# A change to a kernel

A Trainium2 kernel in raw Bass. Each change is traced through the code before it is run; then its result is given, and at the end why.

## The inputs

From the reference program:

~~~python
D_MODEL = 1024
BATCH = 1
SEQ = 2048
DEPTH = 1
D_MIX = D_MODEL
D_POOL = D_MIX // 2
POOL_WINDOWS = (2, 4, 8, 16)
N_POOL_GROUPS = len(POOL_WINDOWS)
POOL_GROUP = D_POOL // N_POOL_GROUPS
D_CONV = D_MIX - D_POOL
CONV_WIDTH = 3
D_PROJ = D_POOL + 3 * D_CONV
N_EXPERTS = 16
N_EXPERT_GROUPS = 4
EXPERTS_PER_GROUP = N_EXPERTS // N_EXPERT_GROUPS
TOP_K = 2
D_EXPERT = D_MODEL // 2
EXPERT_BLOCK = 128
ALPHA = float((2 * DEPTH) ** 0.25)
BETA = float((8 * DEPTH) ** -0.25)
LN_EPS = 1e-5
kernel_name = "hybrid_pool_conv_grouped_moe_deepnorm"
_drawn_inputs = setup_inputs
def setup_inputs(seed: int = 0) -> dict:
    key = jax.random.key(seed)
    ks = jax.random.split(key, 20)
    f32 = jnp.float32
    nrm = lambda k, shape: jax.random.normal(k, shape, f32)
    return {
        "x": nrm(ks[0], (BATCH, SEQ, D_MODEL)),
        "ln_in_g": 1.0 + 0.02 * nrm(ks[1], (D_MODEL,)),
        "ln_in_b": 0.02 * nrm(ks[2], (D_MODEL,)),
        "w_in": nrm(ks[3], (DEPTH, D_MODEL, D_PROJ)) * D_MODEL ** -0.5,
        "pool_w": nrm(ks[4], (DEPTH, N_POOL_GROUPS, POOL_GROUP, POOL_GROUP)) * POOL_GROUP ** -0.5,
        "pool_scale": 1.0 + 0.1 * nrm(ks[5], (DEPTH, D_POOL)),
        "conv_w": nrm(ks[6], (DEPTH, CONV_WIDTH, D_CONV)) * CONV_WIDTH ** -0.5,
        "conv_b": 0.02 * nrm(ks[7], (DEPTH, D_CONV)),
        "w_out": nrm(ks[8], (DEPTH, D_MIX, D_MODEL)) * (D_MIX ** -0.5 * BETA),
        "ln1_g": 1.0 + 0.02 * nrm(ks[9], (DEPTH, D_MODEL)),
        "ln1_b": 0.02 * nrm(ks[10], (DEPTH, D_MODEL)),
        "w_router": nrm(ks[11], (D_MODEL, N_EXPERTS)) * D_MODEL ** -0.5,
        "router_bias": 0.01 * nrm(ks[12], (N_EXPERTS,)),
        "exp_w1": nrm(ks[13], (DEPTH, N_EXPERTS, D_MODEL, D_EXPERT)) * D_MODEL ** -0.5,
        "exp_w3": nrm(ks[14], (DEPTH, N_EXPERTS, D_MODEL, D_EXPERT)) * D_MODEL ** -0.5,
        "exp_w2": nrm(ks[15], (DEPTH, N_EXPERTS, D_EXPERT, D_MODEL)) * (D_EXPERT ** -0.5 * BETA),
        "ln2_g": 1.0 + 0.02 * nrm(ks[16], (DEPTH, D_MODEL)),
        "ln2_b": 0.02 * nrm(ks[17], (DEPTH, D_MODEL)),
    }
def setup_inputs(seed=0):
    import zlib
    import numpy as np
    out = dict(_drawn_inputs(seed))
    spreads = {}
    factors = {}
    for name, (base, spread) in spreads.items():
        noise = np.random.default_rng([zlib.crc32(name.encode()), seed]).standard_normal(out[name].shape)
        drawn = base * np.exp(spread * noise) if base else spread * noise
        out[name] = __import__('jax').numpy.asarray(drawn.astype(out[name].dtype))
    for name, factor in factors.items():
        out[name] = (out[name] * factor).astype(out[name].dtype)
    return out
~~~

## The kernel

This version passes the check below. Parts that the changes do not touch are left out, as marked.

~~~python
from contextlib import ExitStack
import numpy as np
import concourse.bass as bass
import concourse.mybir as mybir
F32 = mybir.dt.float32
F32R = mybir.dt.float32r
I32 = mybir.dt.int32
U32 = mybir.dt.uint32
ACT = mybir.ActivationFunctionType
ALU = mybir.AluOpType
AX = mybir.AxisListType
P = 128
SEQ = 2048
D = 1024
KT = D // P
CHUNK = 512
NCH = SEQ // CHUNK
TPC = CHUNK // P
NT = SEQ // P
WINDOWS = (2, 4, 8, 16)
NG = len(WINDOWS)
HIST = 16
CONV_W = 3
NE = 16
NEG = 4
EPG = NE // NEG
DE = 512
FT = DE // P
ALPHA = float(2.0 ** 0.25)
EPS = 1e-5
UNIT = 2048
RING = 8
RING1 = 4
CU = 12
EU = 6
MU = NCH * CU
NB = 48
NBP = NB + 1
HOT_T = NT // 2
LAST = 4096.0
BIG = 1.0e30
DVE_PER_CHUNK = 62
ALIGN = 128
PHASE = 512
class Chain:
    def __init__(self, eng, sem):
        self.eng, self.sem, self.n, self.turn, self.per = eng, sem, 0, None, 0
    def mark(self, ins):
        ins.then_inc(self.sem, 1)
        self.n += 1
        return self.n if self.turn is None else self.turn * self.per + self.n
    def need(self, value):
        self.eng.wait_ge(self.sem, value)
    def link(self, ins):
        self.need(self.mark(ins))
    def enter(self, turn, per):
        self.turn, self.per, self.at = turn, per, self.n
    def leave(self, turns):
        assert self.n - self.at == self.per, (self.n - self.at, self.per)
        self.turn, self.n = None, self.at + turns * self.per
def carry(eng, sem):
    eng.sem_inc(sem, 1)
def build(nc, x, ln_in_g, ln_in_b, w_in, pool_w, pool_scale, conv_w, conv_b, w_out, ln1_g, ln1_b,
          w_router, router_bias, exp_w1, exp_w3, exp_w2, ln2_g, ln2_b, out):
    h0_dram = nc.dram_tensor("h0_scratch", (SEQ, D), F32).ap()
    h1_dram = nc.dram_tensor("h1_scratch", (SEQ, D), F32).ap()
    sum_dram = nc.dram_tensor("sum_scratch", (SEQ, D), F32).ap()
# ... lines 68 to 73 left out
    with ExitStack() as ctx:
        def sb(name, shape, dt=F32):
            return ctx.enter_context(nc.sbuf_tensor(name, shape, dt))
        def sem(name):
            return ctx.enter_context(nc.semaphore(name))
        def aligned(name, to):
            gap = (to - (nc.sbuf_base + 31) // 32 * 32) % PHASE
            if gap:
                sb(name, [P, gap // 4])
# ... lines 83 to 95 left out
        table = sb("table", [P, 2, NBP], I32)
        nblocks = sb("nblocks", [P, 3], I32)
        half = sb("half", [P, 1])
        ARENA = 15488
# ... lines 100 to 102 left out
        LOW = ARENA - (EU - 2) * UNIT
        class Place:
            def __init__(self, at=arena_at, end=arena_at + 4 * LOW):
                self.at, self.end = at, end
            def __call__(self, name, shape, dt=F32):
                size = 4 * int(np.prod(shape[1:]))
                step = ALIGN if size >= 512 else 32
                self.at = (self.at + step - 1) // step * step
                t = nc.alloc_sbuf_tensor_at(name, shape, dt, offset=self.at)
                self.at += 4 * int(np.prod(shape[1:]))
                assert self.at <= self.end, (name, self.at - self.end)
                return t
# ... lines 115 to 143 left out
        NTE = [P, NT, NE]
# ... lines 145 to 211 left out
        def staged(j):
            return stage[:, j:j + 1, :] if j < 2 else stage_x[:, (j - 1) % 4:(j - 1) % 4 + 1, :]
# ... lines 214 to 218 left out
        acc = [ctx.enter_context(nc.psum_tensor(f"acc{i}", [P, 512], F32)) for i in range(4)]
        aux = ctx.enter_context(nc.psum_tensor("aux", [P, 512], F32))
        tp = [ctx.enter_context(nc.psum_tensor(f"tp{i}", [P, 4, P], F32)) for i in range(2)]
        logits = ctx.enter_context(nc.psum_tensor("logits", [P, 512], F32))
# ... lines 223 to 268 left out
        s_pool_c = sem("pool_chain")
        s_dve_past = sem("dve_past")
        s_pool_past = sem("pool_past")
        s_act_past = sem("act_past")
# ... lines 273 to 289 left out
        s_w2 = sem("w2_used")
# ... lines 291 to 306 left out
        s_fr = sem("final_rstd")
        s_fm = sem("final_scaled")
        s_fn = sem("final_normed")
        s_fo = sem("final_rows")
        s_store = sem("stored")
        block = ctx.enter_context(nc.Block())
        def bc(ap, n=P):
            return ap.rearrange("(a d) -> a d", a=1).to_broadcast([n, ap.shape[0]])
        N_CONST = 7
        @block.sync
        def _(sp):
            def load_mixer(j):
                if j < 8:
                    s0 = 2 if j % 2 == 0 else 0
                    dst = stage[:, j % 2, :].rearrange("p (k s c) -> p k s c", k=KT, s=2)
                    for i in range(2):
                        sp.dma_start(dst[:, :, i], w_in_v[:, :, s0 + i, j // 2, :]).then_inc(s_stage[j % 2], 16)
                else:
                    n, b = divmod(j - 8, 2)
                    dst = stage[:, j % 2, :].rearrange("p (a r c) -> p a r c", a=2, r=2)
                    for i in range(2):
                        sp.dma_start(dst[:, i], w_out_v[:, b, n, i]).then_inc(s_stage[j % 2], 16)
            def x_first(t):
                sp.dma_start(hres[:, t, :], x_rows[t * P:(t + 1) * P, :]).then_inc(s_x0[t], 16)
            x_first(0)
            sp.dma_start(g_in[:], bc(ln_in_g)).then_inc(s_gin, 16)
            sp.dma_start(b_in[:], bc(ln_in_b)).then_inc(s_gin, 16)
            x_first(1)
            for j in range(CU):
                if j >= 2:
                    sp.wait_ge(s_lo, j - 1)
                load_mixer(j)
                if j < 2:
                    x_first(j + 2)
            with sp.Fori(1, NCH) as c:
                for j in range(CU):
                    sp.wait_ge(s_lo, c * CU + j - 1)
                    load_mixer(j)
            def load_expert(ex, j):
                v = (w1_v, w3_v, w2_v)[j // 2]
                kts = v.shape[3] // 2
                src = v[ex // NEG, ex % NEG, :, (j % 2) * kts:(j % 2 + 1) * kts, :]
                dst = staged(j)[:, 0, :].rearrange("p (k c) -> p k c", k=kts)
                sp.dma_start(dst, src).then_inc(s_stage[j], 16)
            for j in (0, 1, 4, 2, 3, 5):
                if j < 2:
                    sp.wait_ge(s_lo, MU - 1 + j)
                elif j == 4:
                    sp.wait_ge(s_mix, 2 * NCH * NG)
                    sp.wait_ge(s_pmhi, NCH * NG)
                elif j == 5:
                    sp.wait_ge(s_log, NT)
                load_expert(0, j)
            for ex in range(1, NE):
                for j in range(EU):
                    sp.wait_ge(s_elo[j // 2], (ex - 1) * 2 + j % 2 + 1)
                    load_expert(ex, j)
        @block.tensor
        def _(pe):
            def three(dst, w_hi, w_lo, x_hi, x_lo, start, stop):
                nc.tensor.matmul(dst, w_hi, x_hi, start=start, stop=False)
                nc.tensor.matmul(dst, w_hi, x_lo, start=False, stop=False)
                return nc.tensor.matmul(dst, w_lo, x_hi, start=False, stop=stop)
            def unit_cols(slot, lo, n):
                return [a[:, slot, lo:lo + n] for a in (ring_hi, ring_lo)]
            def section(slot, which, bank, cols=slice(0, CHUNK)):
                for k in range(KT):
                    w = unit_cols(slot, (2 * k + which) * P, P)
                    mm = three(acc[bank][:, cols], *w, ht_v[0][:, k, cols], ht_v[1][:, k, cols], k == 0, k == KT - 1)
                return mm
# ... lines 377 to 389 left out
            def transpose_tile(rows, sem_out, banks=tp):
                for b in range(2):
                    for q in range(4):
                        k = 4 * b + q
                        mm = nc.tensor.transpose(banks[b][:, q, :], rows[:, k * P:(k + 1) * P], ident[:])
                    mm.then_inc(sem_out, 1)
            def tr_tile(c, t):
                pe.wait_ge(s_h, c * TPC + t + 1)
                if not (isinstance(c, int) and c == 0 and t < 2):
                    pe.wait_ge(s_trlo, (c * TPC + t) * 2)
                if t == 0 and not (isinstance(c, int) and c <= 1):
                    pe.wait_ge(s_h1tc, (c - 1) * TPC * 2)
                transpose_tile(hres[:, t, :] if isinstance(c, int) and c == 0 else hrow[:, t % 2, :], s_tr,
                               first_banks[t] if isinstance(c, int) and c == 0 else tp)
            def pool_map(c, g):
                if isinstance(c, int) and c == 0 and g == 0:
                    pe.wait_ge(s_pw, 2)
                    pe.wait_ge(s_const, 16 * N_CONST)
                pe.wait_ge(s_polo, c * NG + g + 1)
                if not (isinstance(c, int) and c == 0 and g == 0):
                    pe.wait_ge(s_mix, (c * NG + g) * 2)
                three(aux[:], pw_hi[:, g, :], pw_lo[:, g, :], mix_v[0][:, g, :], mix_v[1][:, g, :], True, True)\
                    .then_inc(s_pm, 1)
            def h1_tile(c, t):
                pe.wait_ge(s_h1, c * TPC + t + 1)
                if t >= 1:
                    pe.wait_ge(s_h1tc, (c * TPC + t) * 2)
                transpose_tile(hres[:, t, :], s_h1t)
            def route_tile(c, t):
                pe.wait_ge(s_h1tc, (c * TPC + t + 1) * 2)
                tile = (c * TPC + t)
                dst = logits[:, bass.ds(tile * NE, NE)]
                for k in range(KT):
                    mm = nc.tensor.matmul(dst, h1t[:, k, :], wr[:, k, :], start=(k == 0), stop=(k == KT - 1))
                mm.then_inc(s_log, 1)
            LAST = NCH - 1
# ... lines 426 to 486 left out
            for t in range(2):
                tr_tile(0, t)
            chunk(0, True, False)
            with pe.Fori(1, NCH - 1) as c:
                chunk(c, False, False)
            chunk(LAST, False, True)
            def h1_last(t):
                pe.wait_ge(s_h1, LAST * TPC + t + 1)
# ... lines 495 to 503 left out
            def route_last(t):
                pe.wait_ge(s_h1tc, (LAST * TPC + t + 1) * 2)
                tile = LAST * TPC + t
                for k in range(KT):
                    mm = nc.tensor.matmul(logits[:, tile * NE:(tile + 1) * NE], (h1t, h1t_b)[t % 2][:, k, :], wr[:, k, :],
                                          start=(k == 0), stop=(k == KT - 1))
                mm.then_inc(s_log, 1)
# ... lines 511 to 528 left out
            def x_tile(b):
                pe.wait_ge(s_gat, b * 16 + 16)
                if not (isinstance(b, int) and b == 0):
                    pe.wait_ge(s_xtlo, b * 2)
                transpose_tile(xg[:], s_xt)
            def up(e_of, which, used):
                for h in range(2):
                    pe.wait_ge(s_elo[which], e_of * 2 + h + 1)
                    for q in range(4):
                        k = 4 * h + q
                        xs = unit_cols(2 * which + h, q * 512, 512)
                        mm = three(acc[which][:], xt_hi[:, k, :], xt_lo[:, k, :], *xs,
                                   k == 0, k == KT - 1)
                mm.then_inc(used, 1)
            def down(e_of):
                for h in range(2):
                    pe.wait_ge(s_elo[2], e_of * 2 + h + 1)
                    for q in range(2):
                        k = 2 * h + q
                        for n in range(2):
                            xs = unit_cols(4 + h, q * 1024 + n * 512, 512)
                            mm = three(acc[2 + n][:], ht_hi[:, k, :], ht_lo[:, k, :], *xs,
                                       k == 0, k == FT - 1)
                mm.then_inc(s_w2, 1)
            def hid_tile(b):
                pe.wait_ge(s_hid, b + 1)
                if not (isinstance(b, int) and b == 0):
                    pe.wait_ge(s_htlo, b)
                for q in range(FT):
                    mm = nc.tensor.transpose(aux[:, q * P:(q + 1) * P], hid[:, q * P:(q + 1) * P], ident[:])
                mm.then_inc(s_htr, 1)
            pe.wait_ge(s_tab, 1)
            nb = pe.value_load(nblocks[0:1, 0:1], min_val=NE, max_val=NB)
            pe.sem_inc(s_w2, 1)
            x_tile(0)
# ... lines 564 to 567 left out
            hid_tile(0)
            with pe.Fori(1, nb) as b:
                e_of = pe.value_load(table[0:1, 0, bass.ds(b, 1)], min_val=0, max_val=NE - 1)
                pe.wait_ge(s_xtlo, b * 2 + 2)
                pe.wait_ge(s_silu, b)
# ... lines 573 to 575 left out
                x_tile(b + 1)
                pe_of = pe.value_load(table[0:1, 0, bass.ds(b - 1, 1)], min_val=0, max_val=NE - 1)
                pe.wait_ge(s_htlo, b)
                pe.wait_ge(s_y, b)
                down(pe_of)
                hid_tile(b)
            pe.wait_ge(s_htlo, nb)
            pe.wait_ge(s_y, nb)
            down(NE - 1)
        @block.scalar
        def _(act):
            def split_hi(slot_in, landed, slot):
                act.wait_ge(s_stage[slot_in], landed)
                nc.scalar.copy(ring_hi[:, slot:slot + 1, :], staged(slot_in)).then_inc(s_hi, 1)
            def split_hi_expert(ex, j):
                act.wait_ge(s_stage[j], (ex + 1) * 16 + (MU // 2 * 32 if j < 2 else 0))
                nc.scalar.copy(ring_hi[:, j:j + 1, :], staged(j)).then_inc(s_ehi[j // 2], 1)
            def unit_ahead(c, j, last):
# ... lines 594 to 597 left out
                landed = (c * (CU // 2) + (ja // 2) + 1) * 32
                if not (isinstance(c, int) and c == 0 and j == 0):
                    if j == 0:
                        act.wait_ge(s_out, c * 2 * TPC)
# ... lines 602 to 609 left out
            def tr_hi(c, t):
                for b in range(2):
                    act.wait_ge(s_tr, (c * TPC + t) * 2 + b + 1)
                    bank = first_banks[t] if isinstance(c, int) and c == 0 else tp
                    nc.scalar.copy(ht_v[0][:, 4 * b:4 * b + 4, t * P:(t + 1) * P], bank[b][:]).then_inc(s_trhi, 1)
            def pool_mix_hi(c, g):
                act.wait_ge(s_pm, c * NG + g + 1)
                nc.scalar.activation(mix_v[0][:, g, :], aux[:], ACT.Copy, scale=ps[:, g:g + 1]).then_inc(s_pmhi, 1)
            def conv_mix_hi(c, g):
                act.wait_ge(s_cv, c * NG + g + 1)
                nc.scalar.copy(mix_v[0][:, NG + g, :], cacc[:]).then_inc(s_cvhi, 1)
            def h1t_copy(c, t):
                for b in range(2):
                    act.wait_ge(s_h1t, (c * TPC + t) * 2 + b + 1)
                    nc.scalar.copy(h1t[:, 4 * b:4 * b + 4, :], tp[b][:]).then_inc(s_h1tc, 1)
            def alpha_h1(c, t):
                act.wait_ge(s_h1out[t], c * 16 + 16)
                act.wait_ge(s_h1t, (c * TPC + t + 1) * 2)
                nc.scalar.mul(hres[:, t, :], hres[:, t, :], ALPHA).then_inc(s_ah, 1)
                act.wait_ge(s_ah, c * TPC + t + 1)
                act.dma_start(sum_dram[bass.ds((c * TPC + t) * P, P), :], hres[:, t, :]).then_inc(s_ahout[t], 16)
            def res_load(c, t):
                act.wait_ge(s_ahout[t], c * 16)
                act.wait_ge(s_h0out[t], c * 16)
                act.dma_start(hres[:, t, :], h0_dram[bass.ds((c * TPC + t) * P, P), :]).then_inc(s_hres[t], 16)
            def load_consts():
                with nc.allow_non_contiguous_dma(reason="small vectors by channel"):
                    act.dma_start(cw[:], conv_w[0].rearrange("w (g p) -> p w g", p=P)).then_inc(s_const, 16)
                    act.dma_start(cb[:], conv_b[0].rearrange("(g p) -> p g", p=P)).then_inc(s_const, 16)
                    act.dma_start(ps[:], pool_scale[0].rearrange("(g p) -> p g", p=P)).then_inc(s_const, 16)
                act.dma_start(pw_raw, pool_w[0].rearrange("g c d -> c g d")).then_inc(s_const, 16)
                act.dma_start(wr[:], w_router.rearrange("(k p) e -> p k e", p=P)).then_inc(s_const, 16)
                act.dma_start(g_1[:], bc(ln1_g[0])).then_inc(s_const, 16)
                act.dma_start(b_1[:], bc(ln1_b[0])).then_inc(s_const, 16)
# ... lines 644 to 657 left out
                        res_load(c, j - 5)
                    if j < 8 and j % 2 == 0:
                        if g > 0:
                            conv_mix_hi(c, g - 1)
                        if not (first and g == 0):
                            act.wait_ge(s_cv, c * NG + g)
                        act.wait_ge(s_sec[1], c * NG + g + 1)
                        nc.scalar.copy(zext[:, 2:], acc[1][:]).then_inc(s_free[1], 1)
                    if j < 8 and j % 2 == 1:
                        if g > 0:
                            pool_mix_hi(c, g - 1)
                        act.wait_ge(s_z, c * NG + g + 1)
                        if not (first and g == 0):
                            act.wait_ge(s_mix, (c * NG + g) * 2 - 1)
                        nc.scalar.activation(cacc[:], zext[:, 2:], ACT.Identity, scale=cw[:, 2, g:g + 1],
                                             bias=cb[:, g:g + 1]).then_inc(s_zt, 1)
                        act.wait_ge(s_sec[2], c * NG + g + 1)
                        if not (first and g == 0):
                            act.wait_ge(s_pool, c * NG + g)
                        nc.scalar.copy(vext[:, HIST:], acc[2][:]).then_inc(s_free[2], 1)
                        act.wait_ge(s_pool, c * NG + g + 1)
                        nc.scalar.copy(mix_v[0][:, g, :], sum_a[:, HIST:]).then_inc(s_pohi, 1)
                    if last and j == 9:
                        act.wait_ge(s_used, c * 2 + 1)
                        split_hi_expert(0, 0)
                    if last and j == 10:
                        act.wait_ge(s_out, c * 2 * TPC + TPC)
                        split_hi_expert(0, 1)
                        act.wait_ge(s_sec[3], NCH * NG)
                        split_hi_expert(0, 4)
                    if j == 8:
                        conv_mix_hi(c, 3)
                        if not last:
                            tr_hi(c + 1, 0)
                    if 9 <= j and not last:
                        tr_hi(c + 1, j - 8)
            for t in range(TPC):
                tr_hi(0, t)
                if t < 2:
                    split_hi(t, 32, t)
                if t == 1:
                    load_consts()
            split_hi(0, 64, 2)
            chunk(0, True, False)
            with act.Fori(1, NCH - 1) as c:
                chunk(c, False, False)
            chunk(NCH - 1, False, True)
            act.wait_ge(s_out, NCH * 2 * TPC)
            for t in range(TPC):
                if t >= 2:
                    split_hi_expert(0, t)
                for b in range(2):
                    act.wait_ge(s_h1t, ((NCH - 1) * TPC + t) * 2 + b + 1)
                    if t >= 2:
                        act.wait_ge(s_log, (NCH - 1) * TPC + t - 1)
                    nc.scalar.copy((h1t, h1t_b)[t % 2][:, 4 * b:4 * b + 4, :], last_banks[t % 2][b][:])\
                        .then_inc(s_h1tc, 1)
            alpha_h1(NCH - 1, 0)
            act.wait_ge(s_ex, 1)
            nc.scalar.activation(prob[:], t_a[:], ACT.Exp).then_inc(s_exd, 1)
            for t in range(1, TPC):
                alpha_h1(NCH - 1, t)
            split_hi_expert(0, EU - 1)
            act.wait_ge(s_tab, 1)
            nb = act.value_load(nblocks[0:1, 0:1], min_val=NE, max_val=NB)
            def x_hi(b):
                for h in range(2):
                    act.wait_ge(s_xt, b * 2 + h + 1)
                    nc.scalar.copy(xt_hi[:, 4 * h:4 * h + 4, :], tp[h][:]).then_inc(s_xthi, 1)
            def hid_hi(b):
                act.wait_ge(s_htr, b + 1)
                nc.scalar.copy(ht_hi[:], aux[:].rearrange("p (k t) -> p k t", t=P)).then_inc(s_hthi, 1)
            def silu(b):
                act.wait_ge(s_w1, b + 1)
                if not (isinstance(b, int) and b == 0):
                    act.wait_ge(s_hid, b)
                nc.scalar.activation(act_a[:], acc[0][:], ACT.Silu).then_inc(s_silu, 1)
            def final_scale(b):
                act.wait_ge(s_fr, b + 1)
                act.wait_ge(s_fm, b + 1)
                nc.scalar.mul(nrow[:], nrow[:], frstd[:]).then_inc(s_fn, 1)
            def units_hi(ex, w):
                for j in (2 * w, 2 * w + 1):
                    split_hi_expert(ex, j)
            def turn(b, first):
                e_of = act.value_load(table[0:1, 0, bass.ds(b, 1)], min_val=0, max_val=NE - 1)
                ends = act.value_load(table[0:1, 1, bass.ds(b, 1)], min_val=0, max_val=1)
                if not first:
                    ended = act.value_load(table[0:1, 1, bass.ds(b - 1, 1)], min_val=0, max_val=1)
                    hid_hi(b - 1)
                if not (isinstance(b, int) and b < 2):
                    final_scale(b - 2)
                silu(b)
                with act.If(ends > 0):
                    units_hi(e_of + 1, 0)
                act.wait_ge(s_w3, b + 1)
                x_hi(b + 1)
                with act.If(ends > 0):
                    units_hi(e_of + 1, 1)
                if not first:
                    act.wait_ge(s_w2, b + 1)
                    carry(act, s_act_past)
                    with act.If(ended > 0):
                        units_hi(e_of, 2)
            x_hi(0)
            act.wait_ge(s_plist, 1)
            act.dma_start(g_2[:], bc(ln2_g[0])).then_inc(s_fg, 16)
            act.dma_start(b_2[:], bc(ln2_b[0])).then_inc(s_fg, 16)
            turn(0, True)
            turn(1, False)
            with act.Fori(2, nb) as b:
                turn(b, False)
            hid_hi(nb - 1)
            final_scale(act.value_load(nblocks[0:1, 2:3], min_val=NE - 2, max_val=NB - 2))
            final_scale(act.value_load(nblocks[0:1, 1:2], min_val=NE - 1, max_val=NB - 1))
        @block.vector
        def _(dve):
            ch = Chain(dve, s_dve)
            V = nc.vector
            def split_lo(slot_in, count, slot):
                dve.wait_ge(s_hi, count)
                hi, lo = (a[:, slot:slot + 1, :] for a in (ring_hi, ring_lo))
                V.tensor_tensor(lo, staged(slot_in), hi.bitcast(F32), ALU.subtract).then_inc(s_lo, 1)
            def unit_ahead(c, j, last):
                ja = j + RING1 - 1
                if ja >= CU and last:
                    return
                split_lo(ja % 2, c * CU + ja + 1, ja % RING1)
            def norm_stats(rows):
                V.bn_stats(stats[:, 0, :], rows[:, 0:512])
                ch.link(V.bn_stats(stats[:, 1, :], rows[:, 512:1024]))
                carry(dve, s_dve_past)
                ch.link(V.bn_aggr(mv[:], stats[:].rearrange("p a b -> p (a b)")))
                V.tensor_scalar(vareps[:], mv[:, 1:2], EPS, None, ALU.add).then_inc(s_ve, 1)
            def norm_rows(n, rows, g, b, done):
                ch.link(V.scalar_tensor_tensor(out=rows, in0=rows, scalar=mv[:, 0:1], in1=g, op0=ALU.subtract, op1=ALU.mult))
                dve.wait_ge(s_rstd, n + 1)
                V.scalar_tensor_tensor(out=rows, in0=rows, scalar=rstd[:], in1=b, op0=ALU.mult, op1=ALU.add).then_inc(done, 1)
            def ln_h(c, t, n):
                if isinstance(c, int) and c == 0:
                    rows = hres[:, t, :]
                    dve.wait_ge(s_x0[t], 16)
                else:
                    rows = hrow[:, t % 2, :]
                    dve.wait_ge(s_x[t % 2], ((c - 1) * 2 + t // 2 + 1) * 16)
                norm_stats(rows)
                if isinstance(c, int) and c == 0 and t == 0:
                    dve.wait_ge(s_gin, 32)
                if isinstance(c, int) and c == 0 and t == 2:
                    tr_lo(0, 1)
                norm_rows(n, rows, g_in[:], b_in[:], s_h)
            def ln_h1(c, t, n):
                rows = hres[:, t, :]
                dve.wait_ge(s_res, c * 2 * TPC + TPC + t + 1)
                norm_stats(rows)
                norm_rows(n, rows, g_1[:], b_1[:], s_h1)
            def tr_lo(c, t):
                for b in range(2):
                    dve.wait_ge(s_trhi, (c * TPC + t) * 2 + b + 1)
                    cols = (slice(None), slice(4 * b, 4 * b + 4), slice(t * P, (t + 1) * P))
                    bank = first_banks[t] if isinstance(c, int) and c == 0 else tp
                    V.tensor_tensor(ht_v[1][cols], bank[b][:], ht_v[0][cols].bitcast(F32), ALU.subtract)\
                        .then_inc(s_trlo, 1)
            def z_rows(c, g):
                dve.wait_ge(s_sec[0], c * NG + g + 1)
                dve.wait_ge(s_free[1], c * NG + g + 1)
                ch.mark(V.tensor_copy(zext[:, 0:2], zhist[:, g, :]))
                V.tensor_tensor(zext[:, 2:], zext[:, 2:], acc[0][:], ALU.mult).then_inc(s_z, 1)
                dve.wait_ge(s_z, c * NG + g + 1)
                V.tensor_copy(zhist[:, g, :], zext[:, CHUNK:]).then_inc(s_free[0], 1)
            def pool_rows(c, g):
                w = WINDOWS[g]
                n = HIST + CHUNK
                dve.wait_ge(s_free[2], c * NG + g + 1)
                if not (isinstance(c, int) and c == 0 and g == 0):
                    dve.wait_ge(s_pohi, c * NG + g)
                ch.link(V.tensor_copy(vext[:, 0:HIST], vhist[:, g, :]))
                src, k = vext, 1
                bufs = [sum_b, sum_a]
                levels = w.bit_length() - 1
                if levels % 2 == 0:
                    bufs = bufs[::-1]
                for i in range(levels):
                    dst = bufs[i % 2]
                    lo = 2 * k - 1
                    ch.link(V.tensor_tensor(dst[:, lo:n], src[:, lo:n], src[:, lo - k:n - k], ALU.add))
# ... lines 844 to 849 left out
            def conv_rows(c, g):
                dve.wait_ge(s_zt, c * NG + g + 1)
                ch.link(V.scalar_tensor_tensor(out=cacc[:], in0=zext[:, 1:1 + CHUNK], scalar=cw[:, 1, g:g + 1],
                                               in1=cacc[:], op0=ALU.mult, op1=ALU.add))
                ch.link(V.scalar_tensor_tensor(out=cacc[:], in0=zext[:, 0:CHUNK], scalar=cw[:, 0, g:g + 1],
                                               in1=cacc[:], op0=ALU.mult, op1=ALU.add))
            def pooled_split(c, g):
                dve.wait_ge(s_pohi, c * NG + g + 1)
                V.tensor_tensor(mix_v[1][:, g, :], sum_a[:, HIST:], mix_v[0][:, g, :].bitcast(F32),
                                ALU.subtract).then_inc(s_polo, 1)
            def gate_rows(c, g):
                dve.wait_ge(s_sec[3], c * NG + g + 1)
                V.tensor_tensor(cacc[:], cacc[:], acc[3][:], ALU.mult).then_inc(s_cv, 1)
            def conv_lo(c, g):
                dve.wait_ge(s_cvhi, c * NG + g + 1)
                V.tensor_tensor(mix_v[1][:, NG + g, :], cacc[:], mix_v[0][:, NG + g, :].bitcast(F32),
                                ALU.subtract).then_inc(s_mix, 1)
            def pool_mix_lo(c, g):
                dve.wait_ge(s_pmhi, c * NG + g + 1)
                V.scalar_tensor_tensor(out=mix_v[1][:, g, :], in0=aux[:], scalar=ps[:, g:g + 1],
                                       in1=mix_v[0][:, g, :].bitcast(F32), op0=ALU.mult,
                                       op1=ALU.subtract).then_inc(s_mix, 1)
            def residual(c, n, t):
                if n == 0:
                    if isinstance(c, int) and c == 0:
                        dve.wait_ge(s_h, t + 1)
                    else:
                        dve.wait_ge(s_hres[t], c * 16)
                dve.wait_ge(s_out, c * 2 * TPC + n * TPC + t + 1)
                cols = hres[:, t, n * 512:(n + 1) * 512]
                V.scalar_tensor_tensor(out=cols, in0=cols, scalar=ALPHA, in1=acc[t][:], op0=ALU.mult,
                                       op1=ALU.add).then_inc(s_res, 1)
            def first_expert_lo(j):
                dve.wait_ge(s_ehi[j // 2], j % 2 + 1)
                V.tensor_tensor(ring_lo[:, j:j + 1, :], staged(j), ring_hi[:, j:j + 1, :].bitcast(F32),
                                ALU.subtract).then_inc(s_elo[j // 2], 1)
            def chunk(c, first, last):
                n = [TPC if first else (c - 1) * 8 + 2 * TPC]
                def nth():
                    n[0] = n[0] + 1
                    return n[0] - 1
# ... lines 891 to 961 left out
            ch.link(V.reciprocal(edge[:], edge[:]))
            chunk(0, True, False)
            with dve.Fori(1, NCH - 1) as c:
                ch.enter(c - 1, DVE_PER_CHUNK)
                chunk(c, False, False)
                ch.leave(NCH - 2)
            chunk(NCH - 1, False, True)
            first_expert_lo(2)
            first_expert_lo(3)
# ... lines 971 to 978 left out
            def over_e(a):
                return a[:].unsqueeze(2).to_broadcast(NTE)
            def tt(out, a, b, op):
                ch.link(V.tensor_tensor(out, a, b, op))
            def red(out, a, op):
                ch.link(V.tensor_reduce(out, a, AX.X, op))
# ... lines 985 to 1004 left out
            def first_hot(vals, shape, top, eq, hot, iota_ap, far):
                over = lambda a: a[:].unsqueeze(2).to_broadcast(shape)
                red(top[:], vals, ALU.max)
                tt(eq, vals, over(top), ALU.is_equal)
                ch.link(V.scalar_tensor_tensor(out=eq, in0=eq, scalar=-far, in1=iota_ap, op0=ALU.mult, op1=ALU.add))
                red(top[:], eq, ALU.min)
                tt(hot, eq, over(top), ALU.is_equal)
# ... lines 1012 to 1026 left out
            red(row_a[:], t_c[:], ALU.add)
            red(row_b[:], t_d[:], ALU.add)
            tt(row_c[:], row_a[:], row_b[:], ALU.add)
            ch.link(V.reciprocal(row_c[:], row_c[:]))
            tt(gates[:, 0, :], row_a[:], row_c[:], ALU.mult)
            tt(gates[:, 1, :], row_b[:], row_c[:], ALU.mult)
            dve.wait_ge(s_pre, 1)
            before, count = (acc[i][:, 0:NT * NE].rearrange("p (t e) -> p t e", e=NE) for i in range(2))
            ch.link(V.tensor_copy(by_e[:], count.rearrange("p t e -> p e t")))
            ch.link(V.tensor_tensor_scan(*(a[:].rearrange("p e t -> p (e t)") for a in (sums, carries, by_e)), 0.0,
                                         ALU.mult, ALU.add))
            upto = sums[:].rearrange("p e t -> p t e")
            ch.mark(V.tensor_copy(cnt[:], sums[:, :, NT - 1]))
            tt(t_a[:], upto, by_e[:].rearrange("p e t -> p t e"), ALU.subtract)
            tt(t_a[:], t_a[:], before, ALU.add)
            tt(over[:], cnt[:].unsqueeze(2).to_broadcast([P, NE, NE]),
               iota_k[:].unsqueeze(1).to_broadcast([P, NE, NE]), ALU.is_gt)
            red(nblk[:], over[:], ALU.add)
            ch.link(V.tensor_scalar(nblk[:], nblk[:], 1.0, None, ALU.max))
            ch.link(V.tensor_tensor_scan(end[:], ones[:, 0:NE], nblk[:], 0.0, ALU.mult, ALU.add))
            tt(start[:], end[:], nblk[:], ALU.subtract)
            ch.link(V.tensor_scalar(cnt[:], start[:], float(P), None, ALU.mult))
            tt(t_a[:], t_a[:], cnt[:].unsqueeze(1).to_broadcast(NTE), ALU.add)
            tt(t_b[:], t_a[:], oh1[:], ALU.mult)
            tt(t_c[:], t_a[:], oh2[:], ALU.mult)
            red(slot_f[:, 0, :], t_b[:], ALU.add)
            red(slot_f[:, 1, :], t_c[:], ALU.add)
            ch.link(V.tensor_copy(slot_i[:], slot_f[:]))
            ch.link(V.tensor_scalar(blk_i[:], slot_i[:], 7, None, ALU.logical_shift_right))
            ch.link(V.tensor_scalar(rem_i[:], slot_i[:], P - 1, None, ALU.bitwise_and))
            ch.link(V.tensor_copy(blk_f[:], blk_i[:]))
            ch.link(V.tensor_copy(rem_f[:], rem_i[:]))
            for t in range(TPC):
                dve.wait_ge(s_ahout[t], 16 * NCH)
            HOTB, HOTR = [P, NT, NBP], [P, HOT_T, P]
            for k in range(2):
                def per_tile(a, shape):
                    return a.unsqueeze(2).to_broadcast(shape)
                tt(eq_b, iota_b[:, 0:NBP].unsqueeze(1).to_broadcast(HOTB), per_tile(blk_f[:, k, :], HOTB), ALU.is_equal)
                V.tensor_tensor(hot_b[:, k, :, 0, :], eq_b, per_tile(dest[:, k, :], HOTB), ALU.mult)
                ch.mark(V.tensor_tensor(hot_b[:, k, :, 1, :], eq_b, per_tile(gates[:, k, :], HOTB), ALU.mult))
                for i in range(NT // HOT_T):
                    ts = slice(i * HOT_T, (i + 1) * HOT_T)
                    V.tensor_tensor(hot_r[:, k, ts, :], iota_p[:].unsqueeze(1).to_broadcast(HOTR),
                                    per_tile(rem_f[:, k, ts], HOTR), ALU.is_equal).then_inc(s_hot, 1)
                ch.need(ch.n)
            B3 = [P, NBP + 1, NE]
            tt(tb_a[:], end[:].unsqueeze(1).to_broadcast(B3), iota_b[:].unsqueeze(2).to_broadcast(B3), ALU.is_le)
            red(f_e[:], tb_a[:], ALU.add)
            ch.link(V.tensor_scalar(f_e[:], f_e[:], float(NE - 1), None, ALU.min))
            ch.mark(V.tensor_copy(table[:, 0, :], f_e[:, 0:NBP]))
            tt(f_next[:], f_e[:, 0:NBP], f_e[:, 1:], ALU.not_equal)
            ch.link(V.tensor_copy(table[:, 1, :], f_next[:]))
            first_expert_lo(EU - 1)
            dve.wait_ge(s_lst, 1)
            v = acc[2][:, 0:NBP]
            ch.link(V.tensor_scalar(f_t[:], v, LAST - 1.0, None, ALU.add))
            ch.link(V.tensor_scalar(token[:].bitcast(I32), f_t[:], int(LAST) - 1, None, ALU.bitwise_and))
            ch.link(V.tensor_copy(gate[:], acc[2][:, NBP:2 * NBP]))
            ch.link(V.tensor_copy(nblocks[:, 0:1], end[:, NE - 1:NE]))
            ch.link(V.tensor_scalar(nblocks[:, 1:2], end[:, NE - 1:NE], -1.0, None, ALU.add))
            V.tensor_scalar(nblocks[:, 2:3], end[:, NE - 1:NE], -2.0, None, ALU.add).then_inc(s_tab, 1)
            V.tensor_scalar(put_last[:].bitcast(I32), f_t[:], 2 * int(LAST) - 1, None, ALU.bitwise_and)
            ch.link(V.tensor_scalar(f_u[:], v, 2 * LAST - 1.0, None, ALU.add))
            V.tensor_scalar(put_first[:].bitcast(I32), f_u[:], 2 * int(LAST) - 1, None, ALU.bitwise_and).then_inc(s_plist, 1)
            dve.wait_ge(s_tab, 1)
            nb = dve.value_load(nblocks[0:1, 0:1], min_val=NE, max_val=NB)
            def x_lo(b):
                for h in range(2):
                    dve.wait_ge(s_xthi, b * 2 + h + 1)
                    V.tensor_tensor(xt_lo[:, 4 * h:4 * h + 4, :], tp[h][:], xt_hi[:, 4 * h:4 * h + 4, :].bitcast(F32),
                                    ALU.subtract).then_inc(s_xtlo, 1)
            def hid_rows(b):
                dve.wait_ge(s_silu, b + 1)
                dve.wait_ge(s_w3, b + 1)
                if not (isinstance(b, int) and b == 0):
                    dve.wait_ge(s_htr, b)
                col = gate[:, bass.ds(b, 1)]
                V.scalar_tensor_tensor(out=hid[:], in0=act_a[:], scalar=col, in1=acc[1][:], op0=ALU.mult,
                                       op1=ALU.mult).then_inc(s_hid, 1)
            def hid_lo(b):
                dve.wait_ge(s_hthi, b + 1)
                V.tensor_tensor(ht_lo[:], aux[:].rearrange("p (k t) -> p k t", t=P), ht_hi[:].bitcast(F32),
                                ALU.subtract).then_inc(s_htlo, 1)
            def units_lo(ex, w):
                for h in range(2):
                    j = 2 * w + h
                    dve.wait_ge(s_ehi[w], ex * 2 + h + 1)
                    V.tensor_tensor(ring_lo[:, j:j + 1, :], staged(j), ring_hi[:, j:j + 1, :].bitcast(F32),
                                    ALU.subtract).then_inc(s_elo[w], 1)
            def final_rows(b):
                at0 = isinstance(b, int) and b == 0
                dve.wait_ge(s_sgat, b * 16 + 16)
                if not at0:
                    dve.wait_ge(s_put, b * 16)
                dve.wait_ge(s_w2, b + 2)
                for n in range(2):
                    cols = slice(n * 512, (n + 1) * 512)
                    ins = V.tensor_tensor(rrow[:, cols], srow[:, cols], acc[2 + n][:], ALU.add)
                ins.then_inc(s_y, 1)
                dve.wait_ge(s_y, b + 2)
                V.bn_stats(fstats[:, 0, :], rrow[:, 0:512])
                V.bn_stats(fstats[:, 1, :], rrow[:, 512:1024]).then_inc(s_fst, 1)
                dve.wait_ge(s_fst, b * 2 + 1)
                carry(dve, s_dve_past)
                V.bn_aggr(fmv[:], fstats[:].rearrange("p a b -> p (a b)")).then_inc(s_fst, 1)
                if not at0:
                    dve.wait_ge(s_fr, b)
                dve.wait_ge(s_fst, b * 2 + 2)
                V.tensor_scalar(fve[:], fmv[:, 1:2], EPS, None, ALU.add).then_inc(s_fve, 1)
                if at0:
                    dve.wait_ge(s_fg, 32)
                else:
                    dve.wait_ge(s_store, b * 16)
                V.scalar_tensor_tensor(out=nrow[:], in0=rrow[:], scalar=fmv[:, 0:1], in1=g_2[:],
                                       op0=ALU.subtract, op1=ALU.mult).then_inc(s_fm, 1)
            def turn(b, first):
                e_of = dve.value_load(table[0:1, 0, bass.ds(b, 1)], min_val=0, max_val=NE - 1)
                ends = dve.value_load(table[0:1, 1, bass.ds(b, 1)], min_val=0, max_val=1)
                if not first:
                    ended = dve.value_load(table[0:1, 1, bass.ds(b - 1, 1)], min_val=0, max_val=1)
                    hid_lo(b - 1)
                with dve.If(ends > 0):
                    units_lo(e_of + 1, 0)
                hid_rows(b)
                x_lo(b + 1)
                with dve.If(ends > 0):
                    units_lo(e_of + 1, 1)
                if not first:
                    final_rows(b - 1)
                    with dve.If(ended > 0):
                        units_lo(e_of, 2)
            x_lo(0)
            dve.wait_ge(s_elo[2], 2)
            turn(0, True)
            turn(1, False)
            with dve.Fori(2, nb) as b:
                turn(b, False)
            hid_lo(nb - 1)
            final_rows(dve.value_load(nblocks[0:1, 1:2], min_val=NE - 1, max_val=NB - 1))
        @block.gpsimd
        def _(pool):
            G = nc.gpsimd
            ch = Chain(pool, s_pool_c)
            ch.link(G.memset(half[:], -0.5))
            ch.link(G.memset(ident[:], 0.0))
            G.affine_select(out=ident[:], in_=ident[:], compare_op=ALU.not_equal, fill=1.0, base=0,
                            pattern=[[-1, P]], channel_multiplier=1).then_inc(s_cset, 1)
            G.memset(vhist[:], 0.0)
            G.memset(zhist[:], 0.0)
            G.iota(edge[:], pattern=[[0, NG], [1, HIST]], base=1, channel_multiplier=0,
                   allow_small_or_imprecise_dtypes=True).then_inc(s_cset, 1)
            def inv_root(n):
                pool.wait_ge(s_ve, n + 1)
                G.tensor_tensor(rstd[:], vareps[:], half[:], ALU.pow).then_inc(s_rstd, 1)
            def tile_rows(c, t):
                return bass.ds((c * TPC + t) * P, P)
            def h_norm(c, t, n):
                inv_root(n)
                pool.wait_ge(s_h, c * TPC + t + 1)
                carry(pool, s_pool_past)
                pool.dma_start(h0_dram[tile_rows(c, t), :], hrow[:, t % 2, :]).then_inc(s_h0out[t], 16)
            def x_load(c, t):
                if t >= 2:
                    pool.wait_ge(s_tr, (c * TPC + t - 1) * 2)
                    pool.wait_ge(s_h0out[t - 2], c * 16)
                elif not (isinstance(c, int) and c == 1):
                    pool.wait_ge(s_tr, (c * TPC + t - 1) * 2)
                    pool.wait_ge(s_h0out[t + 2], (c - 1) * 16)
                carry(pool, s_pool_past)
                pool.dma_start(hrow[:, t % 2, :], x_rows[tile_rows(c, t), :]).then_inc(s_x[t % 2], 16)
            def h1_norm(c, t, n):
                inv_root(n)
                pool.wait_ge(s_h1, c * TPC + t + 1)
                carry(pool, s_pool_past)
                pool.dma_start(h1_dram[tile_rows(c, t), :], hres[:, t, :]).then_inc(s_h1out[t], 16)
            def chunk(c, first, last):
                n = TPC if first else (c - 1) * 8 + 2 * TPC
                if not last:
                    x_load(c + 1, 0)
                    x_load(c + 1, 1)
                if not first:
                    for t in range(TPC):
                        h1_norm(c - 1, t, n)
                        n = n + 1
                if not last:
                    h_norm(c + 1, 0, n)
                    h_norm(c + 1, 1, n + 1)
                    x_load(c + 1, 2)
                    x_load(c + 1, 3)
                    h_norm(c + 1, 2, n + 2)
                    h_norm(c + 1, 3, n + 3)
            for t in range(TPC):
                inv_root(t)
            chunk(0, True, False)
            with pool.Fori(1, NCH - 1) as c:
                chunk(c, False, False)
            chunk(NCH - 1, False, True)
            for t in range(TPC):
                h1_norm(NCH - 1, t, 8 * NCH - TPC + t)
            pool.wait_ge(s_out, NCH * 2 * TPC)
            pool.dma_start(bias_bc[:], bc(router_bias)).then_inc(s_rin, 16)
            G.iota(iota_e[:], pattern=[[1, NE]], base=0, channel_multiplier=0, allow_small_or_imprecise_dtypes=True)
            G.iota(iota_k[:], pattern=[[P, NE]], base=0, channel_multiplier=0, allow_small_or_imprecise_dtypes=True)
            a = ch.mark(G.memset(upper[:], 1.0))
            G.memset(ones[:], 1.0).then_inc(s_rset, 1)
            ch.need(a)
            G.affine_select(out=upper[:], in_=upper[:], compare_op=ALU.is_gt, fill=0.0, base=0,
                            pattern=[[1, P]], channel_multiplier=-1).then_inc(s_rset, 1)
            G.iota(iota_p[:], pattern=[[1, P]], base=0, channel_multiplier=0, allow_small_or_imprecise_dtypes=True)
            G.iota(iota_b[:], pattern=[[1, NBP + 1]], base=0, channel_multiplier=0,
                   allow_small_or_imprecise_dtypes=True).then_inc(s_rset, 1)
            G.iota(carries[:], pattern=[[0, NE], [1, NT]], base=0, channel_multiplier=0,
                   allow_small_or_imprecise_dtypes=True).then_inc(s_rset, 1)
            pool.wait_ge(s_rset, 4)
            G.tensor_scalar(carries[:], carries[:], 1.0, None, ALU.min).then_inc(s_rset, 1)
            G.iota(dest[:], pattern=[[int(LAST), 2], [P, NT]], base=1, channel_multiplier=1,
                   allow_small_or_imprecise_dtypes=True).then_inc(s_rset, 1)
            pool.wait_ge(s_lst, 1)
            G.memset(xg[:], 0.0).then_inc(s_zero, 1)
            pool.wait_ge(s_tab, 1)
            nb = pool.value_load(nblocks[0:1, 0:1], min_val=NE, max_val=NB)
            def gather(b):
                G.tensor_copy(gat_now[:], token[:, bass.ds(b, 1)]).then_inc(s_gn, 1)
                pool.wait_ge(s_gn, b + 1)
                carry(pool, s_pool_past)
                G.indirect_dma_start(xg[:], None, h1_dram, bass.IndirectOffsetOnAxis(ap=gat_now[:, 0:1], axis=0),
                                     bounds_check=SEQ - 1, oob_is_err=False).then_inc(s_gat, 16)
            def gather_sums(b):
                G.tensor_copy(sum_now[:], token[:, bass.ds(b, 1)]).then_inc(s_sn, 1)
                pool.wait_ge(s_sn, b + 1)
                pool.wait_ge(s_y, b + 1)
                if not (isinstance(b, int) and b < 2):
                    pool.wait_ge(s_put, b * 16 - 16)
                carry(pool, s_pool_past)
                G.indirect_dma_start(srow[:], None, sum_dram, bass.IndirectOffsetOnAxis(ap=sum_now[:, 0:1], axis=0),
                                     bounds_check=SEQ - 1, oob_is_err=False).then_inc(s_sgat, 16)
            def put_sums(b):
                if not (isinstance(b, int) and b == 0):
                    pool.wait_ge(s_put, b * 16)
                G.tensor_copy(put_now[:], put_first[:, bass.ds(b, 1)]).then_inc(s_pn, 1)
                pool.wait_ge(s_pn, b + 1)
                pool.wait_ge(s_y, b + 2)
                carry(pool, s_pool_past)
                G.indirect_dma_start(sum_dram, bass.IndirectOffsetOnAxis(ap=put_now[:, 0:1], axis=0), rrow[:], None,
                                     bounds_check=SEQ - 1, oob_is_err=False).then_inc(s_put, 16)
            def final_root(b):
                pool.wait_ge(s_fve, b + 1)
                G.tensor_tensor(frstd[:], fve[:], half[:], ALU.pow).then_inc(s_fr, 1)
            def final_put(b):
                if not (isinstance(b, int) and b == 0):
                    pool.wait_ge(s_store, b * 16)
                G.tensor_copy(out_now[:], put_last[:, bass.ds(b, 1)]).then_inc(s_on, 1)
                pool.wait_ge(s_fn, b + 1)
                G.tensor_tensor(nrow[:], nrow[:], b_2[:], ALU.add).then_inc(s_fo, 1)
                pool.wait_ge(s_on, b + 1)
                pool.wait_ge(s_fo, b + 1)
                carry(pool, s_pool_past)
                G.indirect_dma_start(out_rows, bass.IndirectOffsetOnAxis(ap=out_now[:, 0:1], axis=0), nrow[:], None,
                                     bounds_check=SEQ - 1, oob_is_err=False).then_inc(s_store, 16)
            def next_rows(b):
                pool.wait_ge(s_xt, b * 2 + 4)
                pool.wait_ge(s_gat, b * 16 + 32)
                gather(b + 2)
            def block_end(b, more):
                put_sums(b)
                final_root(b)
                if more:
                    gather_sums(b + 1)
                final_put(b)
# ... lines 1297 to 1306 left out
            next_rows(0)
            nb1 = pool.value_load(nblocks[0:1, 1:2], min_val=NE - 1, max_val=NB - 1)
            nb2 = pool.value_load(nblocks[0:1, 2:3], min_val=NE - 2, max_val=NB - 2)
            next_rows(1)
            block_end(0, True)
            with pool.Fori(2, nb1) as b:
                next_rows(b)
                block_end(b - 1, True)
            block_end(nb2, True)
            block_end(nb1, False)
            pool.wait_ge(s_gat, nb * 16 + 16)
            pool.wait_ge(s_put, nb * 16)
            pool.wait_ge(s_store, nb * 16)
_INS = ["x", "ln_in_g", "ln_in_b", "w_in", "pool_w", "pool_scale", "conv_w", "conv_b", "w_out", "ln1_g", "ln1_b",
        "w_router", "router_bias", "exp_w1", "exp_w3", "exp_w2", "ln2_g", "ln2_b"]
def kernel(**inputs):
    from concourse import bacc
    from concourse.bass_utils import run_bass_kernel_spmd
    nc = bacc.Bacc("TRN2", target_bir_lowering=False, num_devices=1)
    arrays, args = {}, []
    for name in _INS:
        a = np.ascontiguousarray(inputs[name])
        arrays[f"in_{name}"] = a
        args.append(nc.dram_tensor(f"in_{name}", a.shape, mybir.dt.from_np(a.dtype), kind="ExternalInput").ap())
    out = nc.dram_tensor("out", (1, SEQ, D), F32, kind="ExternalOutput").ap()
# ... lines 1332 to 1335 left out
~~~

## The check

Each version is built for the chip and then run in the instruction-level simulator with its race detector on. The run must end, and the outputs must be finite and agree with the reference within bounds. A version can fail by a data race, a semaphore race, a deadlock, NaN or inf, wrong values, a read of memory that it has not written, or a refusal by the build. The simulator fills memory that was never written with NaN and refuses most reads of bytes that still belong to an earlier tile.

## Change 1, to the kernel above

~~~diff
--- before.py
+++ after.py
@@ -745,11 +745,11 @@
                 if not first:
                     ended = act.value_load(table[0:1, 1, bass.ds(b - 1, 1)], min_val=0, max_val=1)
                     hid_hi(b - 1)
-                if not (isinstance(b, int) and b < 2):
-                    final_scale(b - 2)
                 silu(b)
                 with act.If(ends > 0):
                     units_hi(e_of + 1, 0)
+                if not (isinstance(b, int) and b < 2):
+                    final_scale(b - 2)
                 act.wait_ge(s_w3, b + 1)
                 x_hi(b + 1)
                 with act.If(ends > 0):
@@ -1114,17 +1114,21 @@
                     dve.wait_ge(s_ehi[w], ex * 2 + h + 1)
                     V.tensor_tensor(ring_lo[:, j:j + 1, :], staged(j), ring_hi[:, j:j + 1, :].bitcast(F32),
                                     ALU.subtract).then_inc(s_elo[w], 1)
-            def final_rows(b):
+            def final_sums(b):
                 at0 = isinstance(b, int) and b == 0
                 dve.wait_ge(s_sgat, b * 16 + 16)
                 if not at0:
                     dve.wait_ge(s_put, b * 16)
+                    dve.wait_ge(s_fm, b)
                 dve.wait_ge(s_w2, b + 2)
                 for n in range(2):
                     cols = slice(n * 512, (n + 1) * 512)
                     ins = V.tensor_tensor(rrow[:, cols], srow[:, cols], acc[2 + n][:], ALU.add)
                 ins.then_inc(s_y, 1)
+            def final_rows(b):
+                at0 = isinstance(b, int) and b == 0
                 dve.wait_ge(s_y, b + 2)
+                carry(dve, s_dve_past)
                 V.bn_stats(fstats[:, 0, :], rrow[:, 0:512])
                 V.bn_stats(fstats[:, 1, :], rrow[:, 512:1024]).then_inc(s_fst, 1)
                 dve.wait_ge(s_fst, b * 2 + 1)
@@ -1146,6 +1150,8 @@
                 if not first:
                     ended = dve.value_load(table[0:1, 1, bass.ds(b - 1, 1)], min_val=0, max_val=1)
                     hid_lo(b - 1)
+                if not (isinstance(b, int) and b < 2):
+                    final_rows(b - 2)
                 with dve.If(ends > 0):
                     units_lo(e_of + 1, 0)
                 hid_rows(b)
@@ -1153,17 +1159,21 @@
                 with dve.If(ends > 0):
                     units_lo(e_of + 1, 1)
                 if not first:
-                    final_rows(b - 1)
+                    final_sums(b - 1)
                     with dve.If(ended > 0):
                         units_lo(e_of, 2)
             x_lo(0)
             dve.wait_ge(s_elo[2], 2)
             turn(0, True)
             turn(1, False)
-            with dve.Fori(2, nb) as b:
+            turn(2, False)
+            with dve.Fori(3, nb) as b:
                 turn(b, False)
             hid_lo(nb - 1)
-            final_rows(dve.value_load(nblocks[0:1, 1:2], min_val=NE - 1, max_val=NB - 1))
+            nb1 = dve.value_load(nblocks[0:1, 1:2], min_val=NE - 1, max_val=NB - 1)
+            final_rows(dve.value_load(nblocks[0:1, 2:3], min_val=NE - 2, max_val=NB - 2))
+            final_sums(nb1)
+            final_rows(nb1)
         @block.gpsimd
         def _(pool):
             G = nc.gpsimd
~~~

### Trace

1. The hunks, in the diff's order.
   - Scalar `turn`: `final_scale(b - 2)` (reads `frstd`, rewrites `nrow`, waits `s_fr` and `s_fm`, raises `s_fn`) moves behind `silu(b)` and the first `units_hi`.
   - Vector: the old `final_rows` splits. `final_sums(b)` reads `srow`, `acc[2]`, `acc[3]`, writes `rrow`, raises `s_y`, and gains `dve.wait_ge(s_fm, b)`. `final_rows(b)` keeps `fstats`, `fmv`, `fve`, `nrow` and gains a `carry` on `s_dve_past`.
   - Vector `turn`: `final_rows(b - 2)` follows `hid_lo(b - 1)`; the end of the turn runs `final_sums(b - 1)`.
   - Vector driver: `turn(2, False)` is peeled, `Fori` starts at 3, and the tail becomes rows(nb-2), sums(nb-1), rows(nb-1).

2. Which calls run, by hand.
   - Turn 0 runs neither. Turn 1 runs sums(0). Turn 2 runs rows(0), then sums(1). Turn 3 runs rows(1), sums(2).
   - Turn nb-1 runs rows(nb-3), sums(nb-2). The tail runs rows(nb-2), sums(nb-1), rows(nb-1). Every block gets one of each.
   - `at0` in `final_rows` needs the Python integer 0. Turn 2 is peeled, so `final_rows(0)` gets it and waits `s_fg` 32. Nothing in the loop has index 0, and the peel is legal because `nb` is at least `NE` = 16.
   - The tail indices come from `nblocks[0:1, 2:3]` (end - 2) and `nblocks[0:1, 1:2]` (end - 1), both written before `s_tab`, on which Vector has waited.

3. `s_y` counts. The passing code ends block b at b+2, so one increment precedes; its line falls in a part left out. Unchanged `gather_sums(b)` waits b+1 and `put_sums(b)` waits b+2. `final_rows(b - 2)` in turn b waits for b, and sums(b-2) in turn b-1 made it b. At the tail, rows(nb-2) waits nb, reached by sums(nb-2). The counts agree.

4. Can `rrow` be overwritten while it is still in use? Sums(b) writes it. Its readers for block b-1 are the two `bn_stats`, the `scalar_tensor_tensor` into `nrow`, and the DMA of `put_sums(b-1)`.
   - The DMA is closed by `dve.wait_ge(s_put, b * 16)`.
   - The `nrow` instruction raises `s_fm` to b, and the new wait asks for b. For sums(1) that is 1, raised by rows(0) earlier in turn 2. For sums(nb-1) it is nb-1, raised by rows(nb-2) just above.
   - The statistics are covered by rows(b-1)'s own `s_fst` waits of 2b-1 and 2b.
   The read after write is held by `dve.wait_ge(s_y, b + 2)` on the second add. The first add precedes it on a queue that the Trainium skill's PSUM page calls strict FIFO, and the pair was already signalled by that one increment.

5. `srow` and the banks. `gather_sums(b)` waits `s_y` at b+1, meaning sums(b-1) has read `srow`. `down` for block b-1, in tensor iteration b, waits `s_y` at b, meaning sums(b-2) has read `acc[2]` and `acc[3]`. Sums(b) waits `s_w2` at b+2, after `down` of block b. The matmul and the Vector reads of those banks stay apart.

6. `fstats`, `fmv`, `fve`. `bn_aggr(b)` rewrites `fmv`, last read by the `nrow` instruction of b-1. Sums(b) lies between and waits `s_fm` at b, so that reader has finished. `fstats` was consumed before `s_fst` reached 2b. `fve` is rewritten after `s_fr` b, when Pool has read it for b-1. `s_fst` still grows by two per block in order.

7. `nrow` and `frstd`. Vector writes `nrow` for b after `s_store` b*16, so the store of b-1 has landed. Scalar multiplies after `s_fr` and `s_fm` b+1, Pool adds after `s_fn` b+1, and the store follows `s_fo`. `final_root(b)` overwrites `frstd` after `final_put(b-1)`, which waited `s_fn` at b. The Scalar move changes none of this.

8. Is there a cycle? Middle trip, Vector turn b.
   - `hid_lo(b-1)` needs Scalar `hid_hi(b-1)`, first in Scalar turn b, which needs tensor `hid_tile(b-1)`, at the end of tensor iteration b-1. Its `down(b-2)` needs `s_y` b-1, from sums(b-3) in Vector turn b-2.
   - rows(b-2) needs `s_fr` b-2 and `s_store` (b-2)*16, thus `final_put(b-3)`, which needs Scalar `final_scale(b-3)` in Scalar turn b-1. That call stands behind `silu(b-1)`, fed by tensor iteration b-1 and Vector turn b-2 (`x_lo(b-1)`), and behind the first `units_hi`, whose loads need `s_elo` values from earlier turns. It also needs rows(b-3), from Vector turn b-1. All are earlier.
   - Scalar `final_scale(b-2)` in turn b needs rows(b-2), directly after `hid_lo(b-1)`, before any Vector wait on `silu(b)`, and `final_root(b-2)`.

9. Pool holds the tightest link. Its iteration b-1 is `next_rows(b-1)`, `put_sums(b-2)`, `final_root(b-2)`, `gather_sums(b-1)`, `final_put(b-2)`.
   - The root now waits for Vector turn b. Does anything Vector needs before that stand behind it? `gather_sums(b-1)` feeds sums(b-1), at the end of turn b, after rows(b-2).
   - `x_tile(b+1)` in tensor iteration b needs `gather(b+1)`, issued in `next_rows(b-1)`, ahead of the root. That call waits `s_xt` 2b+2, from `x_tile(b)`, an iteration earlier.
   - `final_put(b-2)` needs Scalar turn b's `final_scale`. This stands behind `silu(b)`, whose `s_w1` b+1 comes from the up product in iteration b. That needs `x_lo(b)` and weights split in turn b-1.
   Each edge goes back in time.

10. First and last trips. Pool runs `next_rows(0)`, `next_rows(1)`, `block_end(0)`. Root 0 waits rows(0) in Vector turn 2, whose `hid_lo(1)` needs tensor iteration 1 with `s_y` 1. At the tail, root nb-2 is fed by tail rows(nb-2), then `gather_sums(nb-1)` lets sums(nb-1) run. The tensor tail needs `s_htlo` nb from the first tail call and `s_y` nb from turn nb-1. Scalar's tail order nb-2, nb-1 matches.

11. Weight units. Scalar `units_hi(e_of + 1, 0)` now precedes `final_scale`, still behind `silu(b)`'s `s_w1` wait. `units_lo(e_of, 2)` still follows sums(b-1), which waits `s_w2` b+1, so `down` of b-1 has finished reading `ring_lo`. The SP load order needs the same `s_elo` values in the same turns.

12. The extra `carry` raises `s_dve_past` once more per block. No printed line waits on it. `unit_ahead`, `chunk` and the other partly left-out bodies do not decide the tail phase. Operands, shapes and memories are otherwise unchanged, and no buffer is added.

13. Weighing: no fault was met. The riskiest new access is the write of `rrow` by `final_sums(b)` while the deferred block b-1 work could still read it; `dve.wait_ge(s_fm, b)` with `s_put` b*16 closes it. The riskiest wait is Pool's `final_root`, which step 9 shows to be acyclic. The forecast is a pass, with slight doubt over the unseen setup lines.

Verdict before the run: it passes the check (chance of passing: 88 in 100).

### Result

The version passed the check. It also gave the right result on a Trainium2 chip.

## Why change 1 passed

A near version failed with a data race:

~~~text
RaceCondition: Single-core race (core 0)
WRITE(rrow_139) without proper synchronization with prior op READ(rrow_139) which is DVE instruction #1200, but this WRITE is only synchronized with DVE instructions through #1199.
[cut]
~~~

From that version to this one:

~~~diff
--- before.py
+++ after.py
@@ -1120,4 +1120,5 @@
                 if not at0:
                     dve.wait_ge(s_put, b * 16)
+                    dve.wait_ge(s_fm, b)
                 dve.wait_ge(s_w2, b + 2)
                 for n in range(2):
~~~

The place most easily broken is the tail: `final_rows` for block nb-2 is followed at once by `final_sums(nb1)`, which overwrites `rrow`. The last Vector reader for nb-2 is the `scalar_tensor_tensor` into `nrow`, which raises `s_fm` to nb-1. `dve.wait_ge(s_fm, b)` with b = nb-1 asks for exactly that.

The near version lacks only this line. Its message says the write is ordered through #1199, not the reader #1200. Likely #1200 is that `scalar_tensor_tensor` and #1199 the `fve` instruction: `final_root` waits `s_fve` before Pool issues `gather_sums`, whose `s_sgat` Vector awaits. That chain stops one instruction short. The tail is likely the site, since inside a turn Scalar waits `s_fm` in `final_scale(b - 2)` before `x_hi(b + 1)`, and `x_lo(b + 1)` awaits it ahead of `final_sums(b - 1)`.

In the passing kernel before the change, `hid_lo` stood behind that reader on Vector; `s_htlo` released `down`, and `s_w2` released the next write. The change puts `final_rows(b - 2)` behind `hid_lo(b - 1)`, losing that chain.

The rule comes from the message and code: a later write on the same engine, here Vector, needs a wait or an explicit drain covering the reader. The skill pages document missing same-engine ordering for read-after-write; for this overwrite, the near version's harm on a chip was not run.

The trace in hindsight. The forecast was right. Step 4 decided it: it named the `nrow` instruction as the reader, matched `s_fm` 1 for sums(1) and nb-1 for sums(nb-1), and pointed to the new wait. Steps 8 to 10 also hold on recount: `final_root` has no backward edge in the printed lines. It did not say that, likely, only the tail lacks another chain. Step 9 relies partly on the left-out tensor lines around the up products, step 3 on an unseen `s_y` increment, and step 12 dismisses the partly left-out bodies without seeing them. The pass settles the deadlock doubt for the tested input.

To carry over. When a stage on one engine is split and its reading half is deferred, check that each next overwrite of the shared buffer waits on the last deferred reader, above all in the tail, where the two halves stand back to back.
